# A change to a kernel

A Trainium2 kernel in raw Bass. Each change is traced through the code before it is run; then its result is given, and at the end why.

## The inputs

From the reference program:

~~~python
D_MODEL = 1024
BATCH = 1
SEQ = 4096
DEPTH = 1
DEC_BATCH = 8
DEC_SEQ = 1
PAST_LEN = 1024
PAGE_SIZE = 128
HEAD_DIM = 64
N_FOX_HEADS = 6
W_FOX = N_FOX_HEADS * HEAD_DIM
SSM_GROUP = 16
N_SSM_GROUPS = 24
W_SSM = N_SSM_GROUPS * SSM_GROUP
SSM_STATE = 64
N_MEM_HEADS = 4
W_MEM = N_MEM_HEADS * HEAD_DIM
N_MEM = 256
W_MIX = W_FOX + W_SSM + W_MEM
IN_SIZES = (W_FOX, W_FOX, W_FOX, N_FOX_HEADS, W_FOX, W_SSM, W_SSM, W_MEM, W_MEM)
D_IN = sum(IN_SIZES)
Q_BLOCK = 128
RMS_EPS = 1e-6
POOL_NUM = 5
POOL_DEN = 4
DT_MIN = 1e-3
DT_MAX = 1e-1
FORGET_BIAS_INIT = 2.0
kernel_name = 'hymba_fox_s5_memory_decoder_step'
~~~

The reference program's inputs, by name, type and shape:

~~~text
x_prompt: float32 [1, 4096, 1024]
x_sample: float32 [8, 1, 1024]
mem_prompt: float32 [1, 256, 1024]
cache_k: float32 [1, 80, 128, 6, 64]
cache_v: float32 [1, 80, 128, 6, 64]
cache_logf: float32 [1, 80, 128, 6]
state_ssm: float32 [1, 8, 24, 64, 2]
cache_mem_k: float32 [1, 8, 256, 4, 64]
cache_mem_v: float32 [1, 8, 256, 4, 64]
page_table: int32 [8, 8]
g_norm: float32 [1, 1024]
w_in: float32 [1, 1024, 2822]
b_f: float32 [1, 6]
lam_re: float32 [1, 24, 64]
lam_im: float32 [1, 24, 64]
log_dt: float32 [1, 24]
b_re: float32 [1, 24, 64, 16]
b_im: float32 [1, 24, 64, 16]
c_re: float32 [1, 24, 16, 64]
c_im: float32 [1, 24, 16, 64]
d_skip: float32 [1, 24, 16]
w_glu: float32 [1, 384, 384]
b_glu: float32 [1, 384]
g_mem: float32 [1, 1024]
w_mem_kv: float32 [1, 1024, 512]
w_out: float32 [1, 1024, 1024]
g_final: float32 [1024]
~~~

## The kernel

This version passes the check below. Parts that the changes do not touch are left out, as marked.

~~~python
from contextlib import ExitStack
import concourse.bass as bass
from concourse import mybir
F32 = mybir.dt.float32
F32R = mybir.dt.float32r
BF16 = mybir.dt.bfloat16
I32 = mybir.dt.int32
I64 = mybir.dt.int64
ALU = mybir.AluOpType
ACT = mybir.ActivationFunctionType
AX = mybir.AxisListType
P = 128
D = 1024
T = 4096
HD = 64
# ... lines 16 to 18 left out
KD = D // P
# ... lines 20 to 28 left out
def at(per, i, n):
    return per * (i + 1) + n
# ... lines 31 to 56 left out
def project_prompt(nc, c, x_prompt, w_in, g_norm, k_out, v_out):
    TB = 1024
# ... lines 59 to 73 left out
    NG = KD * 2
# ... lines 75 to 80 left out
    with ExitStack() as s:
        def sb(name, shape, dt=F32):
            return s.enter_context(nc.sbuf_tensor(name, shape, dt))
        def sem(name):
            return s.enter_context(nc.semaphore(name))
# ... lines 86 to 108 left out
        def _(sp):
            with nc.allow_non_contiguous_dma(reason="1024 gains"):
                sp.dma_start(gn[:], g_norm.rearrange("o (k p) -> p (o k)", p=P)).then_inc(g_loaded, 16)
            with sp.Fori(0, NTB) as i:
                sp.wait_ge(lo_done, at(NG, i, 0))
# ... lines 114 to 123 left out
        def _(dve):
            dve.sem_inc(lo_done, NG)
            dve.sem_inc(wlo_done, NSEG)
# ... lines 127 to 137 left out
            with dve.Fori(0, NTB) as i:
# ... lines 139 to 151 left out
                for g in range(NG):
                    k, h = g // 2, g % 2
                    dve.wait_ge(hi_done, NG * i + g + 1)
# ... lines 155 to 160 left out
        def _(pe):
            pe.sem_inc(proj_done, NO)
            with pe.Fori(0, NTB) as i:
                pe.wait_ge(xn_done, NT * (i + 1))
                for g in range(NG):
                    k, h = g // 2, g % 2
                    pe.wait_ge(lo_done, at(NG, i, g - 1))
# ... lines 168 to 171 left out
                pe.wait_ge(lo_done, at(NG, i, NG))
                for n, (si, m, h) in enumerate(outs):
# ... lines 174 to 179 left out
                    for k in range(KD):
                        for xs, ws in ((xhi, whi), (xlo, whi), (xhi, wlo)):
# ... lines 182 to 184 left out
                            elif SEGS[si][0] == "u":
# ... lines 186 to 188 left out
                            last = pe.matmul(dst, lhsT, rhs, start=(k == 0 and ws is whi and xs is xhi),
                                             stop=(k == KD - 1 and ws is wlo))
                    last.then_inc(proj_done, 1)
        @block.scalar
        def _(act):
            act.sem_inc(evac_done, NO)
            for j in range(2):
                act.sem_inc(f_stored[j], fper[j])
            for j in range(4):
                act.sem_inc(t_stored[j], 16 * 4)
            act.sem_inc(u_stored, 16)
            act.wait_ge(g_loaded, 16)
            with act.Fori(0, NTB) as i:
                for g in range(NG):
                    k, h = g // 2, g % 2
                    act.wait_ge(tr_done, NG * i + g + 1)
# ... lines 205 to 207 left out
                for n, (si, m, h) in enumerate(outs):
# ... lines 209 to 225 left out
                    elif name == "u":
# ... lines 227 to 249 left out
def forget_gates(nc, c, b_f, logf_out):
    NT = T // P
    with ExitStack() as s:
        def sb(name, shape, dt=F32):
            return s.enter_context(nc.sbuf_tensor(name, shape, dt))
        def sem(name):
            return s.enter_context(nc.semaphore(name))
# ... lines 257 to 277 left out
        def _(dve):
# ... lines 279 to 285 left out
            done(dve.tensor_scalar(zn[:], z[:], -1.0, None, ALU.mult))
            done(dve.tensor_tensor(za[:], z[:], zn[:], ALU.min))
            done(dve.tensor_scalar(zn[:], z[:], 0.0, None, ALU.min))
            dve.wait_ge(act_step, 2)
            done(dve.tensor_tensor(lf[:], zn[:], sp_[:], ALU.subtract))
            for h in range(NF):
                dve.tensor_tensor_scan(pre[:, h, :], c.ones[:, 0:NT], lf[:, :, h], 0.0, ALU.mult,
                                       ALU.add).then_inc(dve_step, 1)
            dve.memset(prex[:, 0, :], 0.0).then_inc(dve_step, 1)
            dve.wait_ge(dve_step, 12)
            dve.tensor_copy(prex[:, 1:NT, :], pre[:, :, 0:NT - 1].rearrange("p h t -> p t h")).then_inc(dve_step, 1)
            dve.wait_ge(pe_step, 1)
            dve.tensor_scalar(c.negc[:], cum.rearrange("p (t h) -> p h t", h=NF), -1.0, None, ALU.mult
                              ).then_inc(dve_step, 1)
            dve.wait_ge(pe_step, 2)
            dve.tensor_copy(rows[:, 0, :], c.bank[1][:, 0:P]).then_inc(dve_step, 1)
            dve.wait_ge(pe_step, 3)
            dve.tensor_copy(rows[0:NF * NT - P, 1, :], c.bank[2][0:NF * NT - P, 0:P]).then_inc(dve_step, 1)
            dve.wait_ge(dve_step, 16)
            dve.sem_inc(dve_step, 1)
        @block.scalar
        def _(act):
            act.wait_ge(dve_step, 3)
            act.activation(ez[:], za[:], ACT.Exp).then_inc(act_step, 1)
            act.wait_ge(act_step, 1)
            act.activation(sp_[:], ez[:], ACT.Ln, bias=1.0).then_inc(act_step, 1)
        @block.tensor
        def _(pe):
            pe.wait_ge(dve_step, 13)
            pe.matmul(cum, c.upper[:], lf[:].rearrange("p t h -> p (t h)"), start=True, stop=False)
            pe.matmul(cum, c.ones[:], prex[:].rearrange("p t h -> p (t h)"), start=False, stop=True
                      ).then_inc(pe_step, 1)
            pe.wait_ge(dve_step, 14)
            negc = c.negc[:].rearrange("p h t -> p (h t)")
            pe.transpose(c.bank[1][:, 0:P], negc[:, 0:P], c.ident[:]).then_inc(pe_step, 1)
            pe.transpose(c.bank[2][0:NF * NT - P, 0:P], negc[:, P:NF * NT], c.ident[:]).then_inc(pe_step, 1)
def fox_prompt(nc, c, k_out, v_out):
    NB = T // 512
    NT = T // P
    KG = 4
    k_h = k_out.rearrange("l o (t p) h d -> (l o h) p t d", p=P)
    v_h = v_out.rearrange("l o (g t p) h d -> (l o h) g p t d", p=P, t=KG)
    q_h = c.q_t.rearrange("(h d) t -> h d t", d=HD)
    g_h = c.gate_t.rearrange("(h d) t -> h d t", d=HD)
    m_h = c.mix_t.rearrange("(h d) t -> h d t", d=HD)
    c_h = c.negc_rows.rearrange("h (o t) -> h o t", o=1)
    SB, XB, NPRE, TB, OB = 2, 2, 3, 5, 6
    pre = [(b, r, ch, 512 if ch < b else (r + 1) * P) for b in range(NB) for r in range(4) for ch in range(b + 1)]
    pre_end = [4 * (b + 1) * (b + 2) // 2 for b in range(NB)]
    main = [(b, j, max(0, (j - 4 * b) * P)) for b in range(NB) for j in range(4 * b + 4)]
    main_end = [sum(4 * x + 4 for x in range(b + 1)) for b in range(NB)]
    NPR, NMN = len(pre), len(main)
    NG = NT // KG
    LASTB = NB - 1
    QS = 4
    with ExitStack() as s:
        def sb(name, shape, dt=F32):
            return s.enter_context(nc.sbuf_tensor(name, shape, dt))
        def sem(name):
            return nc.alloc_semaphore(name)
        q2 = sb("q2", [P, 2, 512])
        qhi = sb("qhi", [P, QS, 512], F32R)
        qlo = sb("qlo", [HD + 2, QS, 512], F32R)
        qone = sb("qone", [HD + 2, QS, 512], F32R)
        ktok = sb("ktok", [P, NT, HD])
        khl = sb("khl", [P, NT, 2, HD])
        kst = sb("kst", [P, T], F32R)
        kone = sb("kone", [HD + 2, T], F32R)
        vone = sb("vone", [P, NT, P])
        gate = sb("gate_a", [HD, T])
        ncol = sb("ncol", [P, NT])
        p = sb("p", [P, 3, 512])
        pm = sb("pm", [P, 4, NB])
        nm = sb("nm", [P, 2, 4])
        mrow = sb("mrow", [4, 2, P], F32R)
        rec = sb("rec", [HD, 512])
        on = sb("on", [HD, 512])
        og = sb("og", [HD, 2, 512])
        q_in = [sem("q_in0"), sem("q_in1")]
        g_in = [sem(f"g_in{b}") for b in range(NB)]
        k_in, ones_set = sem("k_in"), sem("ones_set")
        vc_in = [sem(f"vc_in{g}") for g in range(NG)]
        q_ready, khl_done, ktr, kst_done, kone_done = (sem(n) for n in ("q_ready", "khl_done", "ktr", "kst_done", "kone_done"))
        pre_s, pre_max, nm_done, nm_tr, mrow_done, m_in = (sem(n) for n in ("pre_s", "pre_max", "nm_done", "nm_tr", "mrow_done", "m_in"))
        sc, ex, pv = sem("scores"), sem("exp_done"), sem("pv_done")
        o_rec, o_norm, o_gated = sem("o_rec"), sem("o_norm"), sem("o_gated")
        o_stored = [sem("o_stored0"), sem("o_stored1")]
        block = s.enter_context(nc.Block())
        def heads(engine, body):
            with engine.Fori(0, NF - 1) as h:
                body(h, False)
            body(NF - 1, True)
        @block.sync
        def _(sp):
            def load_q(h, b):
                sp.dma_start(q2[0:HD, b % 2, :], q_h[h, :, 512 * b:512 * (b + 1)]).then_inc(q_in[b % 2], 16)
                sp.dma_start(q2[HD:P, b % 2, :], q_h[h, :, 512 * b:512 * (b + 1)]).then_inc(q_in[b % 2], 16)
                sp.dma_start(gate[:, 512 * b:512 * (b + 1)], g_h[h, :, 512 * b:512 * (b + 1)]).then_inc(g_in[b], 16)
            def load_vc(h, g):
                sp.dma_start(vone[:, KG * g:KG * (g + 1), 0:HD], v_h[h, g]).then_inc(vc_in[g], 16)
                sp.dma_start(kone[HD + 1:HD + 2, 512 * g:512 * (g + 1)].bitcast(F32), c_h[h, :, 512 * g:512 * (g + 1)]
                             ).then_inc(vc_in[g], 16)
            def m_row(h, b):
                sp.wait_ge(mrow_done, NB * h + b + 1)
                sp.dma_start(qlo[HD:HD + 1, b % QS, :].bitcast(F32), mrow[:, b % 2, :].bitcast(F32)).then_inc(m_in, 16)
            def store(h, b):
                sp.wait_ge(o_gated, NB * h + b + 1)
                sp.dma_start(m_h[h, :, 512 * b:512 * (b + 1)], og[:, b % 2, :]).then_inc(o_stored[b % 2], 16)
            def body(h, last):
                for b in range(NB):
# ... lines 396 to 414 stand in the diff
            load_q(0, 1)
            sp.wait_ge(ones_set, 5)
# ... lines 417 to 422 stand in the diff
        @block.gpsimd
        def _(pool):
            pool.memset(vone[:, :, HD:P], 1.0).then_inc(ones_set, 1)
            pool.wait_ge(ones_set, 1)
            pool.memset(kone[HD:HD + 2, :].bitcast(F32), 1.0).then_inc(ones_set, 1)
            pool.wait_ge(ones_set, 2)
            pool.memset(qlo[HD:HD + 2, :, :].bitcast(F32), 0.0).then_inc(ones_set, 1)
            pool.wait_ge(ones_set, 3)
            pool.memset(qone[HD:HD + 2, :, :].bitcast(F32), 1.0).then_inc(ones_set, 1)
            pool.wait_ge(ones_set, 4)
            pool.memset(qone[HD:HD + 1, :, :].bitcast(F32), 0.0).then_inc(ones_set, 1)
        @block.vector
        def _(dve):
            dve.sem_inc(pre_max, NPR)
            dve.sem_inc(o_norm, NB)
            for j in range(2):
                dve.sem_inc(o_stored[j], 16 * NB // 2)
            def split_k(h):
                dve.wait_ge(k_in, 16 * (h + 1))
                dve.tensor_copy(khl[:, :, 0, :].bitcast(F32R), ktok[:]).then_inc(khl_done, 1)
                dve.wait_ge(khl_done, 2 * h + 1)
                dve.tensor_tensor(khl[:, :, 1, :].bitcast(F32R), ktok[:], khl[:, :, 0, :], ALU.subtract).then_inc(khl_done, 1)
            def split_q(h, b):
                n, d = 3 * (NB * h + b), b % QS
                dve.wait_ge(q_in[b % 2], 32 * (NB // 2 * h + b // 2 + 1))
                dve.tensor_copy(qhi[:, d, :], q2[:, b % 2, :]).then_inc(q_ready, 1)
                dve.wait_ge(q_ready, n + 1)
                dve.tensor_copy(qone[0:HD, d, :], qhi[0:HD, d, :].bitcast(F32)).then_inc(q_ready, 1)
                dve.tensor_tensor(qlo[0:HD, d, :], q2[0:HD, b % 2, :], qhi[0:HD, d, :].bitcast(F32), ALU.subtract).then_inc(q_ready, 1)
            def k_one(h, g):
                dve.wait_ge(kst_done, NG * h + g + 1)
                dve.tensor_copy(ncol[:, KG * g:KG * (g + 1)], c.negc[:, h, KG * g:KG * (g + 1)]).then_inc(kone_done, 1)
                dve.tensor_copy(kone[0:HD, 512 * g:512 * (g + 1)], kst[0:HD, 512 * g:512 * (g + 1)].bitcast(F32)
                                ).then_inc(kone_done, 1)
            def maxima(h, n0, n1):
                for n in range(n0, n1):
                    b, r, ch, w = pre[n]
                    dve.wait_ge(pre_s, NPR * h + n + 1)
                    dve.tensor_reduce(pm[:, r, ch:ch + 1], c.bank[XB + n % NPRE][:, 0:w], AX.X, ALU.max
                                      ).then_inc(pre_max, 1)
                    if n + 1 == pre_end[b]:
                        dve.wait_ge(pre_max, at(NPR, h, n + 1))
                        dve.tensor_reduce(nm[:, b % 2, :], pm[:, :, 0:b + 1], AX.X, ALU.max, negate=True
                                          ).then_inc(nm_done, 1)
                        dve.wait_ge(nm_tr, NB * h + b + 1)
                        dve.tensor_copy(mrow[:, b % 2, :], c.bank[TB][0:4, 0:P]).then_inc(mrow_done, 1)
            def finish(h, b):
                dve.wait_ge(pv, at(NMN, h, main_end[b]))
                ob = c.bank[OB + b % 2]
                dve.reciprocal(rec[:], ob[HD:P, :]).then_inc(o_rec, 1)
                dve.wait_ge(o_rec, NB * h + b + 1)
                dve.tensor_tensor(on[:], ob[0:HD, :], rec[:], ALU.mult).then_inc(o_norm, 1)
                dve.wait_ge(o_norm, at(NB, h, b + 1))
                dve.wait_ge(g_in[b], 16 * (h + 1))
                dve.wait_ge(o_stored[b % 2], at(16 * NB // 2, h, 16 * (b // 2)))
                dve.tensor_tensor(og[:, b % 2, :], on[:], gate[:, 512 * b:512 * (b + 1)], ALU.mult
# ... lines 479 to 510 stand in the diff
            act.sem_inc(ex, NMN)
            def k_turned(h, g):
                act.wait_ge(ktr, NG * h + g + 1)
                act.activation(kst[:, 512 * g:512 * (g + 1)], c.bank[TB][:], ACT.Copy).then_inc(kst_done, 1)
            def body(h, last):
                for n, (b, j, q0) in enumerate(main):
                    if j == 0:
                        act.wait_ge(kone_done, 2 * (NG * h + b + 1))
                    act.wait_ge(sc, NMN * h + n + 1)
                    act.wait_ge(pv, at(NMN, h, n - 2))
                    act.activation(p[:, n % 3, q0:512], c.bank[n % SB][:, q0:512], ACT.Exp,
                                   bias=ncol[:, j:j + 1]).then_inc(ex, 1)
                    if b == LASTB and not last and j and j % KG == 0:
                        k_turned(h + 1, j // KG - 1)
                if not last:
                    k_turned(h + 1, NG - 1)
            for g in range(NG):
                k_turned(0, g)
            heads(act, body)
        @block.tensor
        def _(pe):
            pe.sem_inc(pv, NMN)
            def turn_k(h, g):
                pe.wait_ge(khl_done, 2 * (h + 1))
                if not (isinstance(h, int) and h == 0 and g == 0):
                    pe.wait_ge(kst_done, NG * h + g)
                for t in range(KG):
                    tr = pe.transpose(c.bank[TB][:, t * P:(t + 1) * P],
                                      khl[:, KG * g + t, :, :].rearrange("p a d -> p (a d)"), c.ident[:])
                tr.then_inc(ktr, 1)
            def maxima_to_rows(h, b, turned):
                pe.wait_ge(nm_done, NB * h + b + 1)
                pe.wait_ge(kst_done, turned)
                pe.transpose(c.bank[TB][0:4, 0:P], nm[:, b % 2, :], c.ident[:]).then_inc(nm_tr, 1)
            def first_pass(h, n0, n1):
                for n in range(n0, n1):
                    b, r, ch, w = pre[n]
                    if r == 0 and ch == 0:
                        pe.wait_ge(q_ready, 3 * (NB * h + b + 1))
                        pe.wait_ge(kone_done, 2 * (NG * h + b + 1))
                        pe.wait_ge(vc_in[b], 32 * (h + 1))
                    pe.wait_ge(pre_max, at(NPR, h, n - NPRE + 1))
                    q = slice(r * P, (r + 1) * P)
                    bank = c.bank[XB + n % NPRE]
                    mm = pe.matmul(bank[:, 0:w], qone[:, b % QS, q], kone[:, 512 * ch:512 * ch + w],
                                   start=True, stop=True)
                    if ch == b:
                        mm = pe.matmul(bank[:, w - P:w], c.identb[:], c.mask_qk[:], start=False, stop=True,
                                       skip_group_check=True)
                    mm.then_inc(pre_s, 1)
            def weighted(h, n):
                b, j, q0 = main[n]
                pe.wait_ge(ex, at(NMN, h, n + 1))
                if j == 0:
                    pe.wait_ge(o_norm, at(NB, h, b - 1))
                pe.matmul(c.bank[OB + b % 2][:, q0:512], vone[:, j, :], p[:, n % 3, q0:512], start=(j == 0),
                          stop=(j == 4 * b + 3), skip_group_check=True).then_inc(pv, 1)
            def body(h, last):
# ... lines 569 to 576 stand in the diff
                    mm = pe.matmul(bank[:, q0:512], kone[:, j * P:(j + 1) * P], qlo[:, b % QS, q0:512], start=False, stop=True)
                    if j >= 4 * b:
# ... lines 579 to 601 stand in the diff
                if not last:
                    turn_k(h + 1, NG - 1)
            turn_k(0, 0)
            pe.wait_ge(ones_set, 5)
# ... lines 606 to 612 stand in the diff
    NB = T // 512
    MT = NMEM // P
    with ExitStack() as s:
        def sb(name, shape, dt=F32):
            return s.enter_context(nc.sbuf_tensor(name, shape, dt))
        def sem(name):
            return s.enter_context(nc.semaphore(name))
        x = sb("mem_x", [P, MT, D])
        w = sb("mem_w", [P, KD, 2 * WM])
        gm = sb("mem_g", [P, KD])
        xt = sb("mem_xt", [P, KD, NMEM])
        junk = sb("mem_junk", [P, D], BF16)
        ss, rin, rstd = sb("mem_ss", [P, MT]), sb("mem_rin", [P, MT]), sb("mem_rstd", [P, MT])
        kv = sb("mem_kv", [P, MT, 2 * WM])
        kt = sb("mem_kt", [P, 2, NMEM])
        q = sb("mem_q", [P, 2, 2, 512])
        gate = sb("mem_gate", [HD, 2, NM, 512])
        nmax, tot, rtot = sb("mem_nmax", [P, 2, NM]), sb("mem_tot", [P, 2, NM]), sb("mem_rtot", [P, 2, NM])
        p = sb("mem_p", [P, 2, NM, NMEM])
        pn = sb("mem_pn", [P, 2, NM, NMEM])
        pt = sb("mem_pt", [P, 2, NM, MT, 512])
        og = sb("mem_og", [HD, 2, NM, 512])
        loaded, step, powed, pe1 = sem("mem_loaded"), sem("mem_step"), sem("mem_powed"), sem("mem_pe")
        q_in = [sem("mem_q_in0"), sem("mem_q_in1")]
        s_done, max_done, exp_done, norm_done, tr_done, pt_done = (
            sem(n) for n in ("mem_s", "mem_max", "mem_exp", "mem_norm", "mem_tr", "mem_ptd"))
        r_done, o_done, og_done = sem("mem_r"), sem("mem_o"), sem("mem_ogd")
        o_stored = [sem("mem_st0"), sem("mem_st1")]
        kv_stored = sem("mem_kv_stored")
        block = s.enter_context(nc.Block())
        NT = 4
        q_v = c.qm_t.rearrange("(a p) (b t) -> b p a t", p=P, t=512)
        g_v = c.gate_t[WF + WS:D].rearrange("(h d) (b t) -> b d h t", d=HD, t=512)
        m_v = c.mix_t[WF + WS:D].rearrange("(h d) (b t) -> b d h t", d=HD, t=512)
        @block.sync
        def _(sp):
            with nc.allow_non_contiguous_dma(reason="1024 gains"):
                sp.dma_start(gm[:], g_mem.rearrange("o (k p) -> p (o k)", p=P)).then_inc(loaded, 16)
            sp.dma_start(x[:], mem.rearrange("o (t p) d -> p (o t) d", p=P)).then_inc(loaded, 16)
            sp.dma_start(w[:], w_kv.rearrange("o (k p) n -> p (o k) n", p=P)).then_inc(loaded, 16)
            with sp.Fori(0, NB // 2) as i:
                for j in range(2):
                    sp.wait_ge(og_done, at(2 * NM, i, (j - 1) * NM + NM))
                    sp.dma_start(q[:, j], q_v[2 * i + j]).then_inc(q_in[j], 16)
                    sp.dma_start(gate[:, j], g_v[2 * i + j]).then_inc(q_in[j], 16)
        @block.gpsimd
        def _(pool):
            pool.wait_ge(step, MT + 1)
            pool.tensor_tensor(rstd[:], rin[:], c.minus_half[:, 0:MT], ALU.pow).then_inc(powed, 1)
        @block.vector
        def _(dve):
            for sem_ in (og_done,):
                dve.sem_inc(sem_, 2 * NM)
            dve.sem_inc(pt_done, 4 * NT)
            dve.sem_inc(norm_done, 2 * NT * NM)
            dve.wait_ge(loaded, 48)
            for t in range(MT):
                dve.tensor_tensor_reduce(junk[:], x[:, t, :], x[:, t, :], 1.0, 0.0, ALU.mult, ALU.add,
                                         ss[:, t:t + 1]).then_inc(step, 1)
                dve.wait_ge(step, t + 1)
            dve.tensor_scalar(rin[:], ss[:], 1.0 / D, EPS, ALU.mult, ALU.add).then_inc(step, 1)
            dve.wait_ge(powed, 1)
            for t in range(MT):
                dve.tensor_scalar(x[:, t, :], x[:, t, :], rstd[:, t:t + 1], None, ALU.mult).then_inc(step, 1)
            for k in range(KD):
                dve.wait_ge(pe1, k + 1)
                dve.tensor_scalar(xt[:, k, :], c.bank[k % 4][:, 0:NMEM], gm[:, k:k + 1], None, ALU.mult
                                  ).then_inc(step, 1)
            for t in range(MT):
                dve.wait_ge(pe1, KD + t + 1)
                dve.tensor_copy(kv[:, t, :], c.bank[4 + t][:]).then_inc(step, 1)
            dve.wait_ge(pe1, KD + MT + 1)
            dve.tensor_copy(kt[:].rearrange("p a n -> p (a n)"), c.bank[0][:]).then_inc(step, 1)
            def prepare(i, j, t):
                n = 4 * j + t
                for a in range(2):
                    dve.wait_ge(s_done, 16 * i + 2 * n + a + 1)
                    dve.tensor_reduce(nmax[:, t % 2, a:NM:2],
                                      c.bank[2 * (t % 2) + a][:].rearrange("p (h k) -> p h k", h=2), AX.X, ALU.max,
                                      negate=True).then_inc(max_done, 1)
            def finish(i, j, t):
                n = 4 * j + t
                dve.wait_ge(exp_done, at(2 * NT * NM, i, NM * (n + 1)))
                dve.reciprocal(rtot[:, t % 2, :], tot[:, t % 2, :]).then_inc(r_done, 1)
                dve.wait_ge(r_done, 8 * i + n + 1)
                dve.wait_ge(tr_done, at(32, i, 4 * (n - 1)))
                for h in range(NM):
                    dve.tensor_scalar(pn[:, t % 2, h, :], p[:, t % 2, h, :], rtot[:, t % 2, h:h + 1], None,
                                      ALU.mult).then_inc(norm_done, 1)
                for b in range(2):
                    dve.wait_ge(tr_done, at(32, i, 4 * n + 2 * b + 2))
                    dve.tensor_copy(pt[:, j, 2 * b:2 * b + 2, :, t * P:(t + 1) * P],
                                    c.bank[4 + b][:].rearrange("p (h k q) -> p h k q", h=2, k=MT)).then_inc(pt_done, 1)
            with dve.Fori(0, NB // 2) as i:
                for j in range(2):
                    prepare(i, j, 0)
                    for t in range(NT):
                        if t + 1 < NT:
                            prepare(i, j, t + 1)
                        finish(i, j, t)
# ... lines 713 to 719 left out
        def _(act):
            act.sem_inc(exp_done, 2 * NT * NM)
            for j in range(2):
                act.sem_inc(o_stored[j], 16)
# ... lines 724 to 742 left out
        def _(pe):
            pe.sem_inc(tr_done, 32)
# ... lines 745 to 801 left out
        def sem(name):
            return s.enter_context(nc.semaphore(name))
# ... lines 804 to 900 left out
def ssm_constants(nc, c, a):
    with ExitStack() as s:
        def sb(name, shape, dt=F32):
            return s.enter_context(nc.sbuf_tensor(name, shape, dt))
        def sem(name):
            return s.enter_context(nc.semaphore(name))
# ... lines 907 to 969 left out
        def _(dve):
# ... lines 971 to 1075 left out
            dve.sem_inc(ready, 1)
def ssm(nc, c, a, ssm_prompt, ssm_sample):
    NB = 4
    with ExitStack() as s:
        def sb(name, shape, dt=F32):
            return s.enter_context(nc.sbuf_tensor(name, shape, dt))
        def sem(name):
            return s.enter_context(nc.semaphore(name))
# ... lines 1084 to 1137 left out
        def _(dve):
            dve.sem_inc(cg_done, 4)
            dve.sem_inc(small, 2)
            dve.sem_inc(turned, 4)
            dve.sem_inc(toep_done, 2)
# ... lines 1143 to 1196 left out
        def _(act):
            act.sem_inc(sm_done, 2)
            act.sem_inc(ut_done, 2)
            act.sem_inc(y_out, 2)
# ... lines 1201 to 1215 left out
        def _(pe):
            pe.sem_inc(y_done, 2)
# ... lines 1218 to 1266 left out
def sample_attend(nc, c, a):
# ... lines 1268 to 1271 left out
    with ExitStack() as s:
        def sb(name, shape, dt=F32):
            return s.enter_context(nc.sbuf_tensor(name, shape, dt))
        def sem(name):
            return s.enter_context(nc.semaphore(name))
# ... lines 1277 to 1300 left out
        loaded, m_in, p_in, lf_in = sem("at_loaded"), sem("at_m_in"), sem("at_p_in"), sem("at_lf_in")
# ... lines 1302 to 1312 left out
        def _(sp):
# ... lines 1314 to 1316 left out
            sp.dma_start(mk[:], a["cache_mem_k"].rearrange("o b (t p) h d -> p (o b) t (h d)", p=P)).then_inc(m_in, 16)
            sp.dma_start(mv[:], a["cache_mem_v"].rearrange("o b (t p) h d -> p (o b) t (h d)", p=P)).then_inc(m_in, 16)
# ... lines 1319 to 1352 left out
        def _(dve):
# ... lines 1354 to 1359 left out
            dve.sem_inc(k_mul, 2)
# ... lines 1361 to 1389 left out
            dve.wait_ge(m_in, 32)
# ... lines 1391 to 1438 left out
        def _(pe):
            pe.sem_inc(ov, 2)
            pe.sem_inc(o_out, 4)
# ... lines 1442 to 1473 left out
def mix_out(nc, c, a, y_prompt, y_sample):
    NB, TB = T // 512, 512
    NT = TB // P
    NKS = WS // P
    with ExitStack() as s:
        def sb(name, shape, dt=F32):
            return s.enter_context(nc.sbuf_tensor(name, shape, dt))
        def sem(name):
            return s.enter_context(nc.semaphore(name))
# ... lines 1483 to 1564 left out
        def _(dve):
# ... lines 1566 to 1570 left out
            dve.sem_inc(lo_done, KD)
            dve.sem_inc(xo_done, NT)
# ... lines 1573 to 1607 left out
            def project(n, j):
                def finish(t):
                    q = t % 2
                    dve.wait_ge(sq_done, at(NT, n, t + 1))
                    dve.tensor_scalar(rin[:, q:q + 1], ss[:, q:q + 1], 1.0 / D, EPS, M, A_).then_inc(mean_done, 1)
                    dve.wait_ge(rs_done, NT * n + t + 1)
                    dve.scalar_tensor_tensor(xo[:, q], xo[:, q], rstd[:, q:q + 1], gf[:], M, M).then_inc(y_done, 1)
                for t in range(NT):
# ... lines 1616 to 1623 left out
                    if t:
                        finish(t - 1)
                finish(NT - 1)
            schedule(dve, ready, project)
        @block.scalar
        def _(act):
            for j in range(2):
                act.sem_inc(y_st[j], 16 * NT // 2)
            act.sem_inc(hi_done, KD)
            act.sem_inc(sq_done, NT)
# ... lines 1634 to 1670 left out
        def _(pe):
# ... lines 1672 to 1685 left out
            def ready(n, j):
                pe.wait_ge(in_, 64 * n + 64)
                for k in range(NKS):
                    if k == 0:
                        pe.wait_ge(lo_done, at(KD, n, 0))
                    elif k == 2:
# ... lines 1692 to 1776 left out
~~~

## The check

Each version is built for the chip and then run in the instruction-level simulator with its race detector on. The run must end, and the outputs must be finite and agree with the reference within bounds. A version can fail by a data race, a semaphore race, a deadlock, NaN or inf, wrong values, a read of memory that it has not written, or a refusal by the build. The simulator fills memory that was never written with NaN and refuses most reads of bytes that still belong to an earlier tile.

## Change 1, to the kernel above

~~~diff
--- before.py
+++ after.py
@@ -396,19 +396,19 @@
                     if b == 1 and not last:
                         sp.wait_ge(khl_done, 2 * (h + 1))
                         sp.dma_start(ktok[:], k_h[h + 1]).then_inc(k_in, 16)
-                    if b + 2 < NB or not last:
-                        sp.wait_ge(q_ready, 3 * (NB * h + b + 1))
-                        load_q(h + (b + 2) // NB, (b + 2) % NB)
+                    if b + 3 < NB or not last:
+                        sp.wait_ge(q_ready, 3 * (NB * h + b + 2))
+                        load_q(h + (b + 3) // NB, (b + 3) % NB)
                     if b:
                         store(h, b - 1)
-                    if b < LASTB:
-                        m_row(h, b + 1)
+                    if b + 2 < NB:
+                        m_row(h, b + 2)
                 if not last:
                     for g in range(NG):
                         sp.wait_ge(pv, at(NMN, h, main_end[LASTB - 1] + KG * (g + 1)))
                         load_vc(h + 1, g)
-                        if g == 2:
-                            m_row(h + 1, 0)
+                        if g in (2, 5):
+                            m_row(h + 1, g // 3)
                 store(h, LASTB)
             sp.dma_start(ktok[:], k_h[0]).then_inc(k_in, 16)
             load_q(0, 0)
@@ -417,6 +417,9 @@
             for g in range(NG):
                 load_vc(0, g)
             m_row(0, 0)
+            sp.wait_ge(q_ready, 3)
+            load_q(0, 2)
+            m_row(0, 1)
             heads(sp, body)
             for j in range(2):
                 sp.wait_ge(o_stored[j], at(16 * NB // 2, NF, 0))
@@ -479,32 +482,38 @@
                                   ).then_inc(o_gated, 1)
             def body(h, last):
                 for b in range(NB):
-                    if b + 2 < NB or not last:
-                        split_q(h + (b + 2) // NB, (b + 2) % NB)
+                    if b + 2 < NB:
+                        first = pre_end[b + 1] + NPRE
+                        maxima(h, pre_end[b + 1], first)
+                        if b:
+                            finish(h, b - 1)
+                        maxima(h, first, pre_end[b + 2])
+                    else:
+                        finish(h, b - 1)
                     if b == 4 and not last:
                         split_k(h + 1)
-                    if b < LASTB:
-                        first = min(pre_end[b] + NPRE, pre_end[b + 1])
-                        maxima(h, pre_end[b], first)
-                        if b:
-                            finish(h, b - 1)
-                        maxima(h, first, pre_end[b + 1])
-                    else:
-                        finish(h, b - 1)
-                        if not last:
-                            k_one(h + 1, 0)
-                            maxima(h + 1, 0, pre_end[0])
-                            for g in range(1, NG):
-                                k_one(h + 1, g)
-                        finish(h, b)
+                    if b == LASTB and not last:
+                        k_one(h + 1, 0)
+                        maxima(h + 1, 0, pre_end[0])
+                        for g in range(1, 4):
+                            k_one(h + 1, g)
+                        maxima(h + 1, pre_end[0], pre_end[1])
+                        for g in range(4, NG):
+                            k_one(h + 1, g)
+                    if b + 3 < NB or not last:
+                        split_q(h + (b + 3) // NB, (b + 3) % NB)
+                finish(h, LASTB)
             split_k(0)
             split_q(0, 0)
             split_q(0, 1)
             dve.wait_ge(ones_set, 5)
             k_one(0, 0)
             maxima(0, 0, pre_end[0])
-            for g in range(1, NG):
+            k_one(0, 1)
+            maxima(0, pre_end[0], pre_end[1])
+            for g in range(2, NG):
                 k_one(0, g)
+            split_q(0, 2)
             heads(dve, body)
         @block.scalar
         def _(act):
@@ -569,8 +578,8 @@
                 for n, (b, j, q0) in enumerate(main):
                     if j == 0:
                         pe.wait_ge(m_in, 16 * (NB * h + b + 1))
-                        n_pre = pre_end[b]
-                        rows_due = b < LASTB
+                        n_pre = pre_end[b + 1] if b + 2 < NB else NPR
+                        rows_due = b + 2 < NB
                     bank = c.bank[n % SB]
                     pe.wait_ge(ex, at(NMN, h, n - SB + 1))
                     pe.matmul(bank[:, q0:512], kst[:, j * P:(j + 1) * P], qhi[:, b % QS, q0:512], start=True, stop=False)
@@ -579,23 +588,26 @@
                         mm = pe.matmul(bank[:, q0:q0 + P], c.identb[:], c.mask_kq[:], start=False, stop=True,
                                        skip_group_check=True)
                     mm.then_inc(sc, 1)
-                    if b < LASTB:
-                        if n_pre == pre_end[b + 1] and rows_due:
-                            maxima_to_rows(h, b + 1, NG * (h + 1))
+                    if b + 2 < NB:
+                        if n_pre == pre_end[b + 2] and rows_due:
+                            maxima_to_rows(h, b + 2, NG * (h + 1))
                             rows_due = False
-                        upto = min(n_pre + (2 if b else 3), pre_end[b + 1])
+                        upto = min(n_pre + (2 if b else 3), pre_end[b + 2])
                         first_pass(h, n_pre, upto)
                         n_pre = upto
-                    elif not last:
+                    elif b == LASTB and not last:
                         if 2 * KG <= j < 3 * KG:
                             first_pass(h + 1, j - 2 * KG, j - 2 * KG + 1)
-                        elif j == 3 * KG:
-                            maxima_to_rows(h + 1, 0, NG * (h + 1) + 2)
-                            pe.wait_ge(mrow_done, NB * (h + 1) + 1)
+                        elif 4 * KG <= j < 6 * KG:
+                            first_pass(h + 1, j - 3 * KG, j - 3 * KG + 1)
+                        elif j in (3 * KG, 6 * KG):
+                            x = j // (3 * KG) - 1
+                            maxima_to_rows(h + 1, x, NG * (h + 1) + j // KG - 1)
+                            pe.wait_ge(mrow_done, NB * (h + 1) + x + 1)
                     if n:
                         weighted(h, n - 1)
-                    if b < LASTB and j == 4 * b + 3 and rows_due:
-                        maxima_to_rows(h, b + 1, NG * (h + 1))
+                    if b + 2 < NB and j == 4 * b + 3 and rows_due:
+                        maxima_to_rows(h, b + 2, NG * (h + 1))
                     if b == LASTB and not last and j and j % KG == 0:
                         turn_k(h + 1, j // KG - 1)
                 weighted(h, NMN - 1)
@@ -606,7 +618,11 @@
             first_pass(0, 0, pre_end[0])
             maxima_to_rows(0, 0, 1)
             pe.wait_ge(mrow_done, 1)
-            for g in range(1, NG):
+            turn_k(0, 1)
+            first_pass(0, pre_end[0], pre_end[1])
+            maxima_to_rows(0, 1, 2)
+            pe.wait_ge(mrow_done, 2)
+            for g in range(2, NG):
                 turn_k(0, g)
             heads(pe, body)
 def memory_prompt(nc, c, mem, g_mem, w_kv, mk_out, mv_out):
~~~

### Trace

1. Hunks in diff order.
   - SP body: `load_q` runs three blocks ahead instead of two, touching `q2`, `gate`, `q_in`, `g_in`. `m_row` runs two ahead instead of one, touching `mrow`, `qlo` row HD and `m_in`. At the head's end `m_row(h + 1, 0)` and `m_row(h + 1, 1)` follow g = 2 and g = 5.
   - SP prologue: adds `load_q(0, 2)` and `m_row(0, 1)`.
   - DVE body and prologue: maxima run two blocks ahead. `split_q` runs three ahead and moves to the end of the trip. The `k_one` calls are regrouped.
   - PE body: `first_pass` and `maxima_to_rows` run two blocks ahead, and two blocks of the next head run inside block 7.
   - PE prologue: block 1's first pass and row turn are added, using banks 2 to 5.

2. Constants. NB = NG = 8, QS = 4, `pre_end` = `main_end` = 4, 12, 24, 40, 60, 84, 112, 144, and NPR = NMN = 144.

3. Do the q loads overwrite live data? At trip b, `load_q(b+3)` writes `q2[(b+1)%2]`. It waits `q_ready >= 3 * (NB * h + b + 2)`, which is the third operation of split_q(b+1). For b = 0 it waits for 6, which the DVE prologue supplies. For b = 5, gate block 0 of h+1 is written; SP has by then passed store(h, 3), whose wait covers finish(h, 0). For b = 7, gate block 2 is likewise covered. The `q_in[b % 2]` counts are also unmixed, since split_q consumed the slot's previous load before the new issue. Closed by that wait.

4. Does `split_q(b+3)` overwrite a live slot of `qhi`, `qlo` or `qone`? Slot (b+3)%4 last held block b-1. The DVE ran `finish(h, b - 1)` earlier in the trip, after `dve.wait_ge(pv, at(NMN, h, main_end[b]))`, so block b-1's matmuls are complete. At b = 0 slot 3 held block 7 of the previous head, finished by `finish(h, LASTB)`. At b = 7 the write is block 2 of h+1 into slot 2, last held by block 6, just finished. No overlap.

5. First-pass counts. Block 0 has 4 key tiles taking 3 tiles of first pass each: 12 to 24, exactly `pre_end[2]`. Block 1 has 8 tiles taking 2 each: 24 to 40. Block 2 needs 20 with 24 available, block 5 needs 32 with 48 available. The last row turn falls under `j == 4 * b + 3 and rows_due` when the count is exact. All 144 are produced.

6. Can the middle trips deadlock? At b = 1 DVE takes maxima 24, 25, 26 and then finish(0), which needs pv 4. PE issues 24 and 25 at j = 0, then `weighted` for n = 3, then 26 at j = 1. The bank wait for tile 27 needs only the maximum of 24. PE's wait for `q_ready` of block b+2 is met at the end of DVE trip b-1, whose finish(b-2) depends on weighted steps issued before. No cycle.

7. The head change, at b = 7. PE takes tiles 0 to 3 at j = 8..11, a row turn at j = 12, tiles 4 to 11 at j = 16..23, and a row turn at j = 24. The bank-TB waits are `NG * (h + 1) + j // KG - 1`: 2 at j = 12 (turns at j = 4, 8) and 5 at j = 24 (turns at 4, 8, 12, 16, 20). DVE runs k_one(1..3) before maxima 4..11; k_one(3) needs the turn at j = 16. Tile 7 at j = 19 is the first that needs one of those new maxima, after that turn. SP's m_row for block 1 sits after load_vc(5), whose pv threshold is weighted tile 23, issued at j = 24 after the `mrow_done` wait. That wait hangs on DVE only. This closes.

8. Prologue. `turn_k(0, 1)` precedes the first pass over 4..11, and k_one(0, 1) gives `kone_done` 4. `maxima_to_rows(0, 1, 2)` needs kst_done 2. `pe.wait_ge(mrow_done, 2)` guards bank TB before `turn_k(0, 2)`. SP's `load_q(0, 2)` waits q_ready 3, and split_q(0, 2) comes last on DVE. No cycle.

9. Is `m_in` still unambiguous? Its only increments are in `m_row`, 16 per DMA, on one semaphore for all blocks. The reader is `pe.wait_ge(m_in, 16 * (NB * h + b + 1))`. In the old order, m_row(0, 1) needed mrow_done 2, and that needed `maxima_to_rows(h, b + 1, ...)` inside PE's block 0, behind PE's wait for m_in 16. So only one row DMA was ever outstanding.

10. In the new order, follow m_row(0, 0) and m_row(0, 1). SP issues the first after mrow_done 1. It then waits q_ready 3, issues `load_q(0, 2)`, waits mrow_done 2 and issues the second. mrow_done 2 comes from DVE after nm_tr 2, from PE's prologue. That prologue never waits on m_in. The first pass reads `qone` and `kone`, not `qlo`'s row. So both DMAs may be in flight while PE waits for m_in >= 16.

11. Does one SP queue order them? The Trainium skill's DMA page says completion is not FIFO per issuing engine. It also warns that two in-flight DMAs sharing a semaphore let a wait pass on a mix of their increments, and asks for one semaphore per in-flight slot. Nothing in the code orders them. Wait 16 can therefore be met by m_row(0, 1), and block 0's second matmul may then read `qlo[HD]` as the zeros of the memset.

12. Steady state repeats it. m_row(h, b+2) is issued after PE has waited for block b's row only; m_row(h, b+1) may still be running. PE's later wait for 16 * (8h + b + 2) is open to the increments of b+2. The reuse of `mrow[:, b % 2]` two blocks later leans on the same ambiguous wait. At the head change, rows 0 and 1 of h+1 are also both issued before PE's block 0 wait. `q_in`, `o_stored` and `vc_in` use one semaphore per slot; `m_in` has no such split.

13. Forecast. Slots, banks, counts and progress hold up. The fault is `m_in`: two row DMAs outstanding on one semaphore under a wait for the first. It is present from the first block on every build, so the race detector should report it as a semaphore race. A stale-row data race or wrong values could only follow from it. The remaining doubt is whether the detector treats the DMAs of one queue as ordered.

Verdict before the run: it fails with a semaphore race (chance of passing: 14 in 100).

### Result

The version failed with a semaphore race.

~~~text
SemaphoreRace: PE (I-17589) waits for semaphore $158 m_in >= 16, which can be met by SP (I-2530) (incremented it to 16) and also by SP (I-2536) (incremented it to 32): on hardware the wait may pass after either.
~~~

## Trying a fix

Steps 10 and 11 found this fault: `m_row(0, 0)` raises `m_in` to 16 and `m_row(0, 1)` to 32, both from SP, while PE waits for 16. The repair tried gives each in-flight row its own semaphore; parity also covers step 12's steady state, head change and `mrow` reuse.

~~~diff
--- before.py
+++ after.py
@@ -367,5 +367,6 @@
         vc_in = [sem(f"vc_in{g}") for g in range(NG)]
         q_ready, khl_done, ktr, kst_done, kone_done = (sem(n) for n in ("q_ready", "khl_done", "ktr", "kst_done", "kone_done"))
-        pre_s, pre_max, nm_done, nm_tr, mrow_done, m_in = (sem(n) for n in ("pre_s", "pre_max", "nm_done", "nm_tr", "mrow_done", "m_in"))
+        pre_s, pre_max, nm_done, nm_tr, mrow_done = (sem(n) for n in ("pre_s", "pre_max", "nm_done", "nm_tr", "mrow_done"))
+        m_in = [sem("m_in0"), sem("m_in1")]
         sc, ex, pv = sem("scores"), sem("exp_done"), sem("pv_done")
         o_rec, o_norm, o_gated = sem("o_rec"), sem("o_norm"), sem("o_gated")
@@ -388,5 +389,5 @@
             def m_row(h, b):
                 sp.wait_ge(mrow_done, NB * h + b + 1)
-                sp.dma_start(qlo[HD:HD + 1, b % QS, :].bitcast(F32), mrow[:, b % 2, :].bitcast(F32)).then_inc(m_in, 16)
+                sp.dma_start(qlo[HD:HD + 1, b % QS, :].bitcast(F32), mrow[:, b % 2, :].bitcast(F32)).then_inc(m_in[b % 2], 16)
             def store(h, b):
                 sp.wait_ge(o_gated, NB * h + b + 1)
@@ -578,5 +579,5 @@
                 for n, (b, j, q0) in enumerate(main):
                     if j == 0:
-                        pe.wait_ge(m_in, 16 * (NB * h + b + 1))
+                        pe.wait_ge(m_in[b % 2], 16 * (NB // 2 * h + b // 2 + 1))
                         n_pre = pre_end[b + 1] if b + 2 < NB else NPR
                         rows_due = b + 2 < NB
~~~

The next row of one parity is issued only after `mrow_done` for it, which follows PE's turn in block b, after PE waited for row b. Each semaphore thus has one DMA outstanding, and `mrow` reuse is ordered. NB is 8, so each parity gets four rows a head, matching the new count. The risks are one more semaphore and a fault in the three-block q lead or head change that this race hid; the recounted waits show neither. Chance of passing: 88 in 100.

The patched version passed the check.

The run confirms that the parity semaphores cure the race and that no second fault shows in the check; the patched version was not run on a chip. No prefetch distance or overlap is given up, and no other printed place needs the same split. The forecast's "follows PE's turn in block b" does not fit the head change: rows 0 and 1 of the next head are turned in block 7, after PE's waits for rows 6 and 7.

## Why change 1 failed

Where DMAs share a semaphore and a wait counts only some of them, the increment of one that it does not count has to be ordered after that wait, or after the increments that the wait counts. The second row's increment was ordered after neither. The message applies that rule, and the Trainium skill's DMA page agrees. Before the change, the second row was issued only after PE's block 0 had waited for the first.

A chip is exposed too: that page says completion is not FIFO per issuing engine and reports stale data from a shared semaphore. Block 0 could read row HD of `qlo` as the memset's zeros (not run).

The trace in hindsight. Steps 9 to 11 decided it, and they hold. The result settles the doubt in step 13 for this case: the checker does not take the increments of these two DMAs of the SP queue as ordered. Step 12's wider claim, that the steady state and the head change repeat the race, follows from the code, but the run stopped at the first wait. In each head it holds for the waits of blocks 0 to 6. Block 7's wait is not open, since the next row is turned in block 7 behind it. The patched version keeps the same prefetch distances, slots and row order, so its pass supports steps 3 to 8 in the simulator. Step 12's reuse of `mrow` loses its ambiguity there through the parity semaphores.

To carry over. When a prefetch is deepened by one trip, check for each DMA semaphore whether the consumer's wait for one transfer still precedes the issue of the next transfer on it. If it does not, and that wait does not count the next transfer too, the next transfer has to be ordered after the first one's completion, or the in-flight slots need a semaphore each, even when one queue issues them all.
